# A change to a kernel

A Trainium2 kernel in raw Bass. Each change is traced through the code before it is run; then its result is given, and at the end why.

## The inputs

From the reference program:

~~~python
D_MODEL = 1024
BATCH = 1
SEQ = 512
DEPTH = 1
MEM_LEN = 256
POOL_WINDOWS = (2, 4, 8, 16)
POOL_GROUPS = 4
POOL_GROUP_DIM = D_MODEL // 8
POOL_DIM = POOL_GROUPS * POOL_GROUP_DIM
MLA_HEADS = 8
QK_NOPE_DIM = 128
QK_ROPE_DIM = 64
V_HEAD_DIM = 128
Q_LORA_RANK = 384
KV_LORA_RANK = 256
MLA_V_DIM = MLA_HEADS * V_HEAD_DIM
ROPE_THETA = 10000.0
Q_BLOCK = 128
XATTN_HEADS = 4
XATTN_HEAD_DIM = 128
XATTN_DIM = XATTN_HEADS * XATTN_HEAD_DIM
N_BRANCHES = 3
IN_SPLIT_SIZES = (POOL_DIM, Q_LORA_RANK, KV_LORA_RANK, QK_ROPE_DIM, XATTN_DIM, N_BRANCHES * D_MODEL)
D_IN = sum(IN_SPLIT_SIZES)
N_GROUPS = 4
EXPERTS_PER_GROUP = 8
N_EXPERTS = N_GROUPS * EXPERTS_PER_GROUP
TOP_K = 2
D_EXPERT = D_MODEL // 4
MOE_BLOCK = 128
RMS_EPS = 1e-6
NEG_INF = -1e30
DEPTH_2 = 2
HEAD_DIM = 64
A_Q_HEADS = 8
A_KV_HEADS = 2
WINDOW = 128
B_HEADS = 8
WIN_ROWS = 8
WIN_COLS = 16
QCOLS = 16
KCOLS = QCOLS + WIN_COLS
C_Q_HEADS = 8
C_KV_HEADS = 2
A_Q = A_Q_HEADS * HEAD_DIM
BRANCH_WIDTH = A_Q
def setup_inputs(seed=0):
    out = dict(first_inputs(seed))
    for name, value in second_inputs(seed + 1).items():
        if name != "x":
            out[name + "_2"] = value
    return out
def setup_inputs(seed=0):
    import zlib
    import numpy as np
    out = dict(_drawn_inputs(seed))
    spreads = {}
    factors = {'gate_b': 3.481,
     'q_norm_g': 3.494,
     'mem_norm_g': 3.924,
     'b_router_group': 5.914,
     'b_router_expert': 4.364,
     'ffn1_norm_2': 4.73,
     'mix_norm_2': 8.0,
     'sink_a_2': 8.0,
     'rpb_b_2': 6.037,
     'qnorm_c_2': 8.0,
     'knorm_c_2': 8.0,
     'ffn2_norm_2': 4.974,
     'final_norm_2': 2.728}
    for name, (base, spread) in spreads.items():
        noise = np.random.default_rng([zlib.crc32(name.encode()), seed]).standard_normal(out[name].shape)
        drawn = base * np.exp(spread * noise) if base else spread * noise
        out[name] = __import__('jax').numpy.asarray(drawn.astype(out[name].dtype))
    for name, factor in factors.items():
        out[name] = (out[name] * factor).astype(out[name].dtype)
    return out
~~~

## The kernel

This version passes the check below. Parts that the changes do not touch are left out, as marked.

~~~python
import math
from contextlib import ExitStack, contextmanager
import numpy as np
import concourse.bass as bass
from concourse import mybir
F32 = mybir.dt.float32
F32R = mybir.dt.float32r
I32 = mybir.dt.int32
ALU = mybir.AluOpType
ACT = mybir.ActivationFunctionType
AX = mybir.AxisListType
P = 128
# ... lines 13 to 20 left out
N_ACC = 4
# ... lines 22 to 29 left out
GATE, UP, DOWN = "gate", "up", "down"
PLAN = []
for _g, _units in enumerate(GROUPS):
# ... lines 33 to 39 left out
EXIT_BANKS = (0, 2, 1, 3)
EXIT_CHUNKS = [2 * _b + _c for _b in EXIT_BANKS for _c in range(2)]
# ... lines 42 to 60 left out
BRANCH_CHUNKS = 4
# ... lines 62 to 70 left out
for _name, _n in (("ident", P), ("ones", P), ("pairs", P), ("rot64", P),
# ... lines 72 to 90 left out
class Tally:
# ... lines 92 to 109 left out
    def acc(self, b=None):
        if b is None:
# ... lines 112 to 114 left out
    def loop(self, eng, times, first=0, **per):
        per = {(("acc", int(k[3:])) if k.startswith("acc") else k): v for k, v in per.items()}
        assert per["panel"] % 2 == 0, "a loop's body takes panels from both slots alike"
        before = dict(self.n)
# ... lines 119 to 148 left out
BASE_STEPS = EXPERTS // 2
LAST_O = OVERFLOW // 2 - 1
LATE_STEPS = (BASE_STEPS - 1, STEPS - 1)
LATE_BANKS = (2, 6)
NONE = 1024.0
E_COLS = PANEL * P
W_COLS = 2 * E_COLS
PARTS = 3
class Step:
    def __init__(self, M, scores, lo, hi, turns, values, scale, mode="plain", table=None, head=None,
                 opens=False, closes=False, to=None, sink=None):
        self.M, self.scores, self.lo, self.hi, self.turns, self.values = M, scores, lo, hi, turns, values
# ... lines 161 to 173 left out
class Pair:
    def __init__(self, M, query, keys, n, tiles, out, table=None, sink=None, opens=True, closes=True, to=None, late=False,
# ... lines 176 to 178 left out
        self.table, self.sink, self.opens, self.closes, self.to, self.late = table, sink, opens, closes, to, late
# ... lines 180 to 193 left out
def build(nc, mem, x, meta, positions, tables, g1, g2, tab, w8, wp, wexp, y, rows_in, rows_out):
# ... lines 195 to 199 left out
    with ctx:
        X = sb("X", [P, DC, L])
        at = nc.sbuf_base
        h_hi = sb("h_hi", [P, DC, L], F32R)
        e_h_hi = nc.alloc_sbuf_tensor_at("e_h_hi", [P, 2 * W_COLS], F32, offset=at)
        at = nc.sbuf_base
        h_lo = sb("h_lo", [P, DC, L], F32R)
        e_h_lo = nc.alloc_sbuf_tensor_at("e_h_lo", [P, 2 * W_COLS], F32, offset=at)
        at = nc.sbuf_base
# ... lines 209 to 212 left out
        at = nc.sbuf_base
# ... lines 214 to 217 left out
        at = nc.sbuf_base
        merged = sb("merged", [P, DC, L])
# ... lines 220 to 222 left out
        at = nc.sbuf_base
# ... lines 224 to 227 left out
        at = nc.sbuf_base
        w_hi = sb("w_hi", [P, 2, PANEL * P], F32R)
        e_w_hi = nc.alloc_sbuf_tensor_at("e_w_hi", [P, W_COLS], F32, offset=at)
        at = nc.sbuf_base
# ... lines 232 to 234 left out
        at = nc.sbuf_base
# ... lines 236 to 241 left out
        at = nc.sbuf_base
# ... lines 243 to 246 left out
        at = nc.sbuf_base
# ... lines 248 to 252 left out
        at = nc.sbuf_base
# ... lines 254 to 256 left out
        at = nc.sbuf_base
# ... lines 258 to 260 left out
        at = nc.sbuf_base
# ... lines 262 to 275 left out
        ps = ctx.enter_context(nc.psum_tensor("ps", [P, 2 * N_ACC, BANK], F32))
        def table(name):
            return const[:, COLUMNS[name][0]:COLUMNS[name][0] + COLUMNS[name][1]]
        ident, ones, pairs = table("ident"), table("ones"), table("pairs")
# ... lines 280 to 305 left out
        acc_full = [sem(f"acc_full{i}") for i in range(N_ACC)]
# ... lines 307 to 374 left out
        late_lo_done = sem("late_lo_done")
# ... lines 376 to 399 left out
        summed = sem("summed")
# ... lines 401 to 410 left out
        def keys_between(lo, hi):
            return lambda h: kv[rows_of_head(h), L + lo:L + hi]
        def grouped_pairs(kind, meta=True):
# ... lines 414 to 416 left out
            for j in range(4):
                for i in range(4):
# ... lines 419 to 427 left out
                    pairs.append(Pair(
# ... lines 429 to 433 left out
                        late=j == 3, turns=turns))
            if not meta:
                return pairs
            last = 1 if windowed else 4
            n = P * last
            pairs.append(Pair(
                4 * META, lambda h: aux_flat[rows_of_head(h), META_QUERIES:META_QUERIES + P],
                [(keys_between(0, META + P), 0)] if windowed else everything,
                n + META, [FIRST_TILE + k for k in range(last)] + [META_TILE],
                lambda h, at: ps[rows_of_head(h), 2 * ACC_T + 1, at:at + 4 * META],
                table=(lambda h: near) if windowed else None,
                sink=(lambda h: 8 + h) if windowed else None, to="meta", late=True,
# ... lines 446 to 524 left out
        def stretch(tile, at, n=E_COLS):
# ... lines 526 to 534 left out
        late_hi, late_lo = ([tile[:, half, :] for tile in (w_hi, w_lo)] for half in range(2))
        late_at = [stretch(hid_hi, PARTS * W_COLS, SEQ), stretch(hid_lo, PARTS * W_COLS, SEQ)]
        h_rows = x_rows + y_rows
        x_cols = [stretch(aux, 0), p_all[:, 0:E_COLS], o_x_cols[:, :]]
        picked = [[stretch(merged, E_COLS * i) for i in range(4)], x_rows + x_cols[0:2]]
# ... lines 540 to 599 left out
        def v_halves(m, first=False):
# ... lines 601 to 631 left out
        def _(pe):
# ... lines 633 to 645 left out
            def pair(hi, lo, j, n, at=0):
                return hi[:, j, at:at + n], lo[:, j, at:at + n]
            def high_then_low(b, n, weights, acts, low):
                last = len(weights) - 1
                for k, ((wh, _), parts) in enumerate(zip(weights, acts)):
                    for i, v in enumerate(parts):
# ... lines 652 to 654 left out
                for k, ((_, wl), (ah, _)) in enumerate(zip(weights, acts)):
                    for bank, at, m in halves(n):
                        ins = pe.matmul(ps[:, 2 * b + bank, 0:m], wl, ah[:, at:at + m], start=False, stop=k == last)
                ins.then_inc(acc_full[b], 1)
            def product(b, n, weights, acts, ready=None):
                last = len(weights) - 1
                for k, ((wh, wl), (ah, al)) in enumerate(zip(weights, acts)):
                    if ready is not None:
                        pe.wait_ge(ready[0], ready[1] + k + 1)
                    for i, (u, v) in enumerate(((wh, ah), (wh, al), (wl, ah))):
                        for bank, at, m in halves(n):
                            ins = pe.matmul(ps[:, 2 * b + bank, 0:m], u, v[:, at:at + m],
                                            start=(k == 0 and i == 0), stop=(k == last and i == 2))
                ins.then_inc(acc_full[b], 1)
            def turn_values(vT, tiles, b=None):
                pe.wait_ge(raw_q, T.next("raw"))
                b = take(b)
                for t, (at, _) in enumerate(tiles):
                    ins = pe.transpose(ps[:, 2 * b + t // 4, P * (t % 4):P * (t % 4 + 1)], vT[:, at:at + P], ident)
                ins.then_inc(acc_full[b], 1)
# ... lines 675 to 679 left out
            def norm_sum(n, src=None, b=None):
                pe.wait_ge(sums_ready, T.next("sums"))
                b = take(b)
                src = merged[:, 0, :] if src is None else src
                for bank, at, m in halves(n):
                    ins = pe.matmul(ps[:, 2 * b + bank, 0:m], ones, src[:, at:at + m], start=True, stop=True)
                ins.then_inc(acc_full[b], 1)
            def small(lhs, rhs, n, b=None):
# ... lines 688 to 691 left out
                ins.then_inc(acc_full[b], 1)
            def linear(n, acts, ready=None, b=None):
                if ready is None:
# ... lines 695 to 701 left out
            def attention(steps):
                pe.wait_ge(q_ready, T.next("q"))
                def scores(t):
# ... lines 705 to 708 left out
                    last_of = {col: i for i, (_, _, col) in enumerate(s.scores)}
                    seen = set()
                    for i, (lhs, rhs, col) in enumerate(s.scores):
# ... lines 712 to 714 left out
                    ins.then_inc(acc_full[b], 1)
                def turn(t):
# ... lines 717 to 720 left out
                    for m, col in enumerate(s.turns):
                        ins = pe.transpose(out[:, P * m:P * (m + 1)], slots[:, t % (AHEAD + 1), col:col + P], ident)
                    ins.then_inc(acc_full[ACC_T], 1)
                def sum_values(t):
# ... lines 725 to 730 left out
                    for col, row, n, tiles, starts, stops in s.values:
                        for m, v in enumerate(tiles):
                            ins = pe.matmul(out[:, col:col + n], v, pT[:, t % 2, m, row:row + n],
                                            start=starts and m == 0, stop=stops and m == len(tiles) - 1)
                    if s.closes:
                        ins.then_inc(acc_full[ACC_O], 1)
# ... lines 737 to 747 left out
            def paired_attention(pairs, shape, begun=None):
# ... lines 749 to 752 left out
                def scores(t):
# ... lines 754 to 758 left out
                    for k, (keys, col) in enumerate(s.keys):
# ... lines 760 to 766 left out
                def turn(t, h):
# ... lines 768 to 773 left out
                    for m, col in enumerate(s.turns):
                        ins = pe.transpose(turned_of(shape, h)[:, P * m:P * (m + 1)],
                                           slot_of(shape, t, h)[:, col:col + P], ident)
                    ins.then_inc(p_turned, 1)
                def values(t):
# ... lines 779 to 788 left out
                    last = len(s.tiles) - 1
                    for m, tile in enumerate(s.tiles):
                        for h in range(2):
                            pe.matmul(s.out(h, result), vb_flat[:, P * tile + 64 * h:P * tile + 64 * h + 64],
                                      p_tiles(shape, t, h)[:, P * m:P * m + s.M], start=m == 0, stop=m == last)
                    pe.wait_ge(p_inverse, inverted + t + 1)
                    for h in range(2):
                        ins = pe.matmul(s.out(h, spread_to), inverse_of(t, h).to_broadcast([P, 64]), ident[:, 0:s.M],
                                        start=True, stop=True)
                    if s.closes:
                        ins.then_inc(acc_full[ACC_T if s.to == "meta" else ACC_O], 1)
                def coming(t):
                    if t < len(pairs):
                        if begun is not None and pairs[t].late:
# ... lines 803 to 806 left out
                if begun is not None:
                    begun()
                for t in range(len(pairs)):
                    if t == 0 or lead == 1:
                        coming(t + 1)
                    if begun is not None and t == 0:
# ... lines 813 to 825 left out
                if begun is not None:
                    T.next("q")
            def merge(n, o_at, deep, written=None, at=0):
                chunks = 2 * BRANCH_CHUNKS if deep else BRANCH_CHUNKS
                acts = [pair(hid_hi, hid_lo, o_at + k, n, at) for k in range(chunks)]
                written = written or (acc_free[ACC_O], T.now(("acc", ACC_O)) + 1)
                with T.loop(pe, 2, **(MERGE8 if deep else MERGE4)):
                    for two in range(2):
# ... lines 834 to 845 left out
            def out_proj(n):
                ready = (merged_ready, T.now("merged"))
                T.next("merged", DC)
                second = operand[0] is hid_hi
# ... lines 850 to 857 left out
            def sum_of(first, n, of, b):
# ... lines 859 to 862 left out
                ins.then_inc(acc_full[b], 1)
# ... lines 864 to 869 left out
            for two in range(2):
                T.turn = 0
                linear(SEQ, h_all(SEQ), x_written if two == 0 else None)
                linear(SEQ, h_all(SEQ))
                if two == 0:
                    sum_of(DC, MEM, mem_squares, 3)
                for hd in range(2):
                    linear(MEM, mn, mem_parts if two == 0 and hd == 0 else None)
# ... lines 878 to 925 left out
            for k in range(DC):
# ... lines 927 to 929 left out
                for i, (u, v) in enumerate(((wh, ah), (wh, al), (wl, ah))):
                    ins = pe.matmul(ps[0:n, 2 * b, :], u, v, start=(k == 0 and i == 0), stop=(k == DC - 1 and i == 2))
            ins.then_inc(acc_full[b], 1)
# ... lines 933 to 936 left out
            ins.then_inc(acc_full[b_sums], 1)
            pe.wait_ge(acc_free[b], T.n[("acc", b)] + 1)
            b = take()
            for t in range(4):
                ins = pe.transpose(ps[:, 2 * b, n * t:n * (t + 1)], logits_turned[:, P * t:P * (t + 1)], ident[0:n, 0:n])
            ins.then_inc(acc_full[b], 1)
            for t in range(4):
                take(t)
                for c in range(DC):
                    ins = pe.transpose(acc_flat(t)[:, P * c:P * (c + 1)], X[:, c, META + P * t:META + P * (t + 1)], ident)
                ins.then_inc(acc_full[t], 1)
# ... lines 948 to 954 left out
            ins.then_inc(acc_full[b], 1)
# ... lines 956 to 960 left out
            ins.then_inc(acc_full[b], 1)
# ... lines 962 to 965 left out
            ins.then_inc(acc_full[b], 1)
            def turn_x(s):
# ... lines 968 to 970 left out
                for c in range(DC):
                    ins = pe.transpose(acc_flat(0)[:, P * c:P * (c + 1)], x_rows[s % 2][:, P * c:P * (c + 1)], ident)
# ... lines 973 to 988 left out
            def turn_a(of):
                for f in range(2):
                    ins = pe.transpose(ps[:, 6, P * f:P * (f + 1)], of[:, P * f:P * (f + 1)], ident)
                return ins
            def gate_up(n, i):
                if i == 0:
                    pe.wait_ge(x_ready, place(n) + 1)
                    if n > 1:
                        pe.wait_ge(a_done, n - 1)
                for e in range(2):
                    pe.wait_ge(e_in[n % 2][PARTS * e + i], 16 * (n // 2) + 16)
                up_half(2 + n % 2, i, x_cols[n % 2], [e_w[n % 2][e][i] for e in range(2)]).then_inc(up_used, 1)
            def turn(n):
                pe.wait_ge(a_done, n + 1)
                if n % 2:
                    pe.wait_ge(a_ready, n)
                elif n:
                    pe.wait_ge(o_ready, n // 2)
                turn_a(e_act[n % 2]).then_inc(a_turned, 1)
            def down(n):
                late = n == BASE_STEPS - 1
                pe.wait_ge(a_ready, n + 1)
                if n and not late:
                    pe.wait_ge(y_row, place(n))
                for e in range(2):
                    pe.wait_ge(e_in[n % 2][PARTS * e + 2], 16 * (n // 2) + 16)
                down_rows(a_cols[n % 2], [e_w[n % 2][e][2] for e in range(2)], LATE_BANKS[0] if late else 4).then_inc(down_used, 1)
            def o_gate_up(m, i):
                if i == 0:
                    pe.wait_ge(x_ready, o_place(m) + 1)
                    if m:
                        pe.wait_ge(o_done, m)
                for e in range(2):
                    pe.wait_ge(*o_loaded(m, e, i))
                up_half(7, i, x_cols[2], [o_weights(m, e, i) for e in range(2)]).then_inc(o_used, 1)
            def o_turn(m):
                pe.wait_ge(o_done, m + 1)
                pe.wait_ge(a_ready, 2 * m + 2)
                turn_a(o_act).then_inc(o_turned, 1)
            def o_down(m):
                pe.wait_ge(o_ready, m + 1)
                if m < LAST_O:
                    pe.wait_ge(y_row, o_place(m))
                for e in range(2):
                    pe.wait_ge(*o_loaded(m, e, 2))
                down_rows(o_cols, [o_weights(m, e, 2) for e in range(2)], LATE_BANKS[1] if m == LAST_O else 4).then_inc(down_used, 1)
            for b in range(N_ACC):
                pe.wait_ge(acc_free[b], T.n[("acc", b)] + 1)
            for b in range(N_ACC):
                pe.wait_ge(acc_free[b], T.n[("acc", b)] + 1)
            turn_x(0)
            for m in range(OVERFLOW // 2):
                n = 2 * m
                gate_up(n, 0)
                if m:
                    o_gate_up(m - 1, 1)
                gate_up(n, 1)
                if m == 0:
                    turn_x(1)
                gate_up(n + 1, 0)
                if m:
                    o_turn(m - 1)
                    turn_x(o_place(m))
                    o_down(m - 1)
                turn(n)
                if m == 0:
                    turn_x(o_place(m))
                elif n + 2 < BASE_STEPS:
                    turn_x(place(n + 2))
                down(n)
                if m == 0:
                    turn_x(place(n + 2))
                gate_up(n + 1, 1)
                o_gate_up(m, 0)
                if m == LAST_O:
                    o_gate_up(m, 1)
                turn(n + 1)
                if n + 3 < BASE_STEPS:
                    turn_x(place(n + 3))
                down(n + 1)
            o_turn(m)
            o_down(m)
            for b in range(N_ACC):
# ... lines 1072 to 1098 stand in the diff
                pe.wait_ge(squares, 2 * DC + at + 1)
                sq = last_squares(c)
                pe.matmul(ps[0:P // 2, 2 * b, :], ones[:, 0:P // 2], sq[:, META:L], start=at == 0, stop=at == DC - 1)
                pe.matmul(ps[upper, 2 * b, :], joint_weight[:, c:c + 1].to_broadcast([P, P // 2]), sq[:, META:L],
                          start=at == 0, stop=at == DC - 1)
                ins = pe.matmul(ps[upper, 2 * b + 1, 0:META], ones[:, 0:P // 2], sq[:, 0:META], start=at == 0, stop=at == DC - 1)
            ins.then_inc(acc_full[b], 1)
            pe.wait_ge(joint_ready, 1)
            b = take(2)
            pe.matmul(ps[:, 2 * b, :], ones, joint_sum, start=True, stop=True).then_inc(acc_full[b], 1)
            def unit_pair(number, n, first, behind):
                m = n // 2
                step = number // PAIRS
                kind, _, j = PLAN[number % PAIRS]
                deep = deep_of(number)
                late = kind == DOWN and j == 0
                made = 3 * (units_ready(number) - 1)
                held = late or first
                early = deep - 1 if held else deep
                def begun(i):
                    if i == A11:
                        if first:
                            pe.wait_ge(acc_free[0], T.now(("acc", 0)) + 1)
                            pe.wait_ge(b_ready, 3 * QUAD * step + 9)
                        if number == 0:
                            pe.matmul(ps[:, W_BANK, 0:m], ident, const[:, 0:m], start=True, stop=True)
                        if number > 1:
                            pe.wait_ge(corner_taken, 4 * (number - 1))
                        if late:
                            pe.wait_ge(hid_ready, made)
                    if i == S1:
                        if first:
                            pe.wait_ge(acc_free[1], T.now(("acc", 1)) + 1)
                        if number:
                            pe.wait_ge(corner_taken, 4 * (number - 1) + C22 + 1)
                    if i == S2:
                        pe.wait_ge(w_begun, number + 1)
                    if i == S3:
                        pe.wait_ge(q_begun, number + 1)
                    if i == A22:
                        pe.wait_ge(v_added, number + 1)
                    pe.wait_ge(pair_hi, 7 * number + i + 1)
                    for k in range(early):
                        part(i, k, hi_at(number, i), False, PRODUCTS[i].opens and k == 0)
                        part(i, k, hi_at(number, i), True)
                    by, count = PRODUCTS[i].low
                    if by == "pool":
                        pe.wait_ge(pair_lo_pool, 4 * number + count)
                    else:
                        pe.wait_ge(pair_lo_dve, 3 * number + count)
                    for k in range(early):
                        ins = part(i, k, lo_at(number, i), False, False, k == deep - 1)
                    return ins
                def ended(i):
                    third = {A11: 1, S1: 1, S2: 2, A12: 3, S3: 2, S4: 3, A22: 3}[i]
                    if late:
                        pe.wait_ge(hid_ready, made + third)
                    else:
                        pe.wait_ge(b_ready, 3 * QUAD * step + 9 + third)
                    part(i, early, hi_at(number, i), False)
                    part(i, early, hi_at(number, i), True)
                    return part(i, early, lo_at(number, i), False, False, True)
                def part(i, k, weights, low, opening=False, last=False):
                    one = PRODUCTS[i]
                    if kind == DOWN:
                        acts = hidden(number, k, one.acts, 1, m, low)
                    else:
                        acts = (fast_lo if low else fast_hi)[:, k, one.acts * m:(one.acts + 1) * m]
                    return pe.matmul(ps[:, bank_of(number, one.bank), 0:m], weights[:, P * k:P * (k + 1)], acts, start=opening,
                                     stop=last, skip_group_check=held or not one.opens)
                if held:
                    begun(A11)
                    begun(S1)
                    ended(A11).then_inc(product_done, 1)
                    ended(S1).then_inc(product_done, 1)
                else:
                    begun(A11).then_inc(product_done, 1)
                    begun(S1).then_inc(product_done, 1)
                if behind is not None:
                    behind()
                for i in (S2, A12, S3, S4, A22):
                    ins = begun(i)
                    if held:
# ... lines 1182 to 1194 left out
            def mixer(n, at, taken):
# ... lines 1196 to 1198 left out
                for kind in "abc":
                    if kind == "b":
                        with T.loop(pe, 2, **(PAIRED_LOOP if meta else CLOSING_LOOP)):
                            for c in range(2):
# ... lines 1203 to 1206 left out
                                pe.transpose(ps[:, 2 * b, 0:P], t32[:, 0, 0:P], ident).then_inc(acc_full[b], 1)
                                linear(L, h_all(L))
                                b = take()
                                for m in range(8):
                                    ins = pe.transpose(acc_flat(b)[:, P * m:P * (m + 1)],
                                                       v_blocks[:, P * m:P * (m + 1)], ident)
                                ins.then_inc(acc_full[b], 1)
                                pe.wait_ge(q_ready, T.next("q"))
                                paired_attention(blocked_pairs(meta), BLOCKED_B)
                    else:
                        def head_sums():
# ... lines 1218 to 1222 left out
                            ins.then_inc(acc_full[b], 1)
                        def query_sums(j):
# ... lines 1225 to 1233 left out
                            ins.then_inc(acc_full[b], 1)
# ... lines 1235 to 1268 left out
        def _(act):
# ... lines 1270 to 1274 left out
            def full(b=None):
                b, k = T.acc(b)
                act.wait_ge(acc_full[b], k)
# ... lines 1278 to 1285 left out
            def norm(n, n_squares=0, src=None, of=D, to_h=False, to=None):
# ... lines 1287 to 1291 left out
                root(b, as_acc(t32[:, 1, 0:n], n) if to is None else to, n, of)
# ... lines 1293 to 1296 left out
            def attention(steps, kind, base=0):
                def exps(t):
# ... lines 1299 to 1303 left out
                    out = slots[0:s.M, at, s.lo:s.hi]
                    if s.mode == "plain":
                        act.activation(out, score_bank(t)[0:s.M, s.lo:s.hi], ACT.Exp, bias=top,
# ... lines 1307 to 1330 left out
            def paired_attention(pairs, shape):
                base, turned = T.now("p_max"), T.now("p_turned")
                def exp(t, h):
# ... lines 1334 to 1336 left out
                    out = slot_of(shape, t, h)[0:s.M, 0:s.n + (s.sink is not None)]
# ... lines 1338 to 1365 left out
            def merge(n, deep, branch=None):
                with T.loop(act, 2, **(MERGE8 if deep else MERGE4)) as i:
                    def gate(d, use):
# ... lines 1369 to 1371 left out
                        if branch is None:
# ... lines 1373 to 1377 left out
                    for two in range(2):
                        if deep:
                            for one in range(2):
                                use = last_of_panel()
                                last_of_panel()
                                gate(2 * two + one, use)
                        else:
                            uses = [last_of_panel(), last_of_panel()]
                            for one in range(2):
                                gate(2 * two + one, uses[one])
# ... lines 1388 to 1489 left out
            def late_high(late):
                act.wait_ge(down_used, STEPS - 1 + late)
                if late == 0:
                    act.wait_ge(late_share_ready, 1)
                for half in range(2):
                    act.activation(late_hi[late][:, BANK * half:BANK * (half + 1)], ps[:, LATE_BANKS[late] + half, :], ACT.Copy,
                                   scale=late_share[:, late:late + 1]).then_inc(late_hi_done, 1)
            def weigh_picked(t):
                act.wait_ge(picked_in[t], 32)
                for first in exit_parts(picked[0][t], t):
# ... lines 1500 to 1557 left out
            def hidden_high(number, part, m):
                u, (v, count) = unit_pair_of(number), VARIANTS[part]
                if part == 0:
# ... lines 1561 to 1563 left out
                else:
                    act.wait_ge(t_rest, 2 * u + part)
# ... lines 1566 to 1603 left out
            def ffn(step, n=L, chunk=None, load_layer=None):
                m = n // 2
                def chunk_begun(number, row):
                    act.wait_ge(corner_taken, 4 * number + (C21 if row else C12) + 1)
                    if chunk is not None:
# ... lines 1609 to 1617 left out
                for i, (kind, g, j) in enumerate(PLAN):
# ... lines 1619 to 1622 left out
                    late = before == UP and kind == DOWN
                    if late:
# ... lines 1625 to 1628 left out
                    if first:
# ... lines 1630 to 1632 left out
                        if load_layer is not None:
                            act.dma_start(p2[:, :], g2[load_layer, :, :]).then_inc(layer_in, 16)
                    if late:
# ... lines 1636 to 1640 left out
                    if before == UP and not late:
# ... lines 1642 to 1663 left out
                    if before == UP and not late:
# ... lines 1665 to 1669 left out
                    if before == UP and not late:
# ... lines 1671 to 1688 left out
            def mixer(layer, n, at):
                meta = n == L
                for kind in "abc":
# ... lines 1692 to 1708 left out
                    else:
# ... lines 1710 to 1723 left out
                        def swap(c, b=None):
                            m, first = (n, at) if c else (L, 0)
                            src = t32[:, c % 3, first:L] if b is None else acc(b, m)
                            for to in range(4):
                                rows_to, rows_from = slice(32 * to, 32 * to + 32), slice(32 * (to ^ 1), 32 * (to ^ 1) + 32)
                                out = swapped_at[rows_to, c, first:L]
                                act.activation(out if b is None else as_acc(out, m), src[rows_from], ACT.Copy).then_inc(swapped, 1)
# ... lines 1731 to 1764 left out
            def squared(at):
                for c in EXIT_CHUNKS[at:at + 2]:
# ... lines 1767 to 1816 left out
        def _(ve):
            T = Tally()
            def full(b=None):
                b, k = T.acc(b)
                ve.wait_ge(acc_full[b], k)
# ... lines 1822 to 1828 left out
            def two_parts(hi, lo, value, signal):
                ve.tensor_scalar(hi, value, 1.0, None, ALU.mult)
                settle()
                ve.tensor_tensor(lo, value, hi.bitcast(F32), ALU.subtract).then_inc(signal, 1)
            def norm_tail(n, src, gain, chunks, write):
# ... lines 1834 to 1837 left out
                for c in range(chunks):
# ... lines 1839 to 1842 left out
            def to_parts(hi, lo, n):
                def write(c, v, g, r):
# ... lines 1845 to 1847 left out
                    two_parts(hi(c), lo(c), y, h_ready)
# ... lines 1849 to 1855 left out
            def norm_of_summed(n, src, gain, write, layer=None):
                ve.drain().then_inc(sums_ready, 1)
                if layer is not None:
                    ve.wait_ge(layer_in, layer)
                norm_tail(n, src, gain, DC, write)
            def sum_squares(total, tmp, parts):
                ve.tensor_tensor(total, parts[0], parts[0], ALU.mult)
                for part in parts[1:]:
                    ve.tensor_tensor(tmp, part, part, ALU.mult)
# ... lines 1865 to 1867 left out
            def small_tail(b, k, r, src, gain, at, chunks):
# ... lines 1869 to 1872 left out
                for c in range(chunks):
# ... lines 1874 to 1909 left out
            def turn_sum(v, tmp, n, outs, cos=None, at=0):
                ve.tensor_tensor(v, v, cs[:, 0, at:at + n] if cos is None else cos, ALU.mult)
# ... lines 1912 to 1915 left out
            def attention(steps, kind, base=0):
                def first(t):
# ... lines 1918 to 1923 left out
                    if s.mode == "plain":
                        ve.tensor_reduce(stat_max, scores[:, s.lo:s.hi], AX.X, ALU.max)
# ... lines 1926 to 1929 left out
                    ve.tensor_tensor_reduce(out[:, s.lo:s.hi], scores[:, s.lo:s.hi], s.table, -s.scale, 3.0e38,
                                            ALU.add, ALU.min, stat_max).then_inc(max_ready, 1)
                    ve.drain().then_inc(acc_free[b], 1)
                def second(t):
# ... lines 1934 to 1943 left out
                    out = slots[0:s.M, at, s.lo:s.hi]
# ... lines 1945 to 1962 left out
            def paired_attention(pairs, shape, where, begun=None, later=None):
                scored, turned, exped, kept = T.now("p_scores"), T.now("p_turned"), T.now("p_exp"), T.now("p_spread")
                def first(t, h):
# ... lines 1966 to 1978 left out
                    if s.sink is not None:
# ... lines 1980 to 2014 left out
                if begun is not None:
                    begun()
                for t in range(len(pairs)):
# ... lines 2018 to 2026 left out
                    if later is not None and t == 1:
# ... lines 2028 to 2035 left out
                last = len(pairs) - 1
                if pairs[last - 1].closes:
                    finish(last - 1)
                    settle()
                weigh_out(last)
                finish(last)
# ... lines 2042 to 2045 left out
            def merge(n, deep, first, into, at=0, opens=False, between=()):
                by = at
                behind = list(between)
                def quarter(i):
# ... lines 2050 to 2057 left out
                    def up(d, g):
# ... lines 2059 to 2076 left out
                        if into:
                            settle()
                            hi, lo = (hid_hi, hid_lo) if first else (h_hi, h_lo)
                            two_parts(hi[at], lo[at], merged[at], merged_ready)
                    for two in range(2):
                        if deep:
                            for one in range(2):
                                up(2 * two + one, gate(2 * two + one))
                        else:
                            g = [gate(2 * two), gate(2 * two + 1)]
                            for one in range(2):
                                up(2 * two + one, g[one])
# ... lines 2089 to 2112 left out
            def route():
# ... lines 2114 to 2172 left out
                for slot, one in enumerate((one_1, one_2)):
# ... lines 2174 to 2216 left out
                two = both.rearrange("p (s n) -> p s n", s=2)
                tt(two, picks.rearrange("p (s n) -> p s n", s=2), D.unsqueeze(1).to_broadcast([P, 2, per * EXPERTS]), ALU.mult)
# ... lines 2219 to 2294 left out
            def parts_of(n, src, gain, hi, lo, in_):
                def lo_part(c):
                    ve.wait_ge(normed_hi, uses[c])
                    ve.tensor_tensor(lo(c), t32[:, 2 * (c % 2), 0:n], hi(c).bitcast(F32), ALU.subtract).then_inc(h_ready, 1)
# ... lines 2299 to 2347 left out
            for part in (c1, c2, c3):
                ve.scalar_tensor_tensor(ang, turns, -part, ang, ALU.mult, ALU.add)
# ... lines 2350 to 2473 left out
            for late, step in enumerate(LATE_STEPS):
                for t in range(4):
                    ve.tensor_scalar(late_at[late][:, P * t:P * (t + 1)], route_table("count"), float(P * t),
# ... lines 2477 to 2502 left out
            def late_low(late):
                for half in range(2):
                    ve.wait_ge(late_hi_done, 2 * late + half + 1)
                    cols = slice(BANK * half, BANK * (half + 1))
                    ve.scalar_tensor_tensor(late_lo[late][:, cols], ps[:, LATE_BANKS[late] + half, :], late_share[:, late:late + 1],
                                            late_hi[late][:, cols].bitcast(F32), ALU.mult, ALU.subtract).then_inc(late_lo_done, 1)
            def sum_picked(t):
                both = zip(exit_parts(picked[0][t], t), exit_parts(picked[1][t], t))
                for half, (first, second) in enumerate(both):
                    ve.wait_ge(weighed, t + half + 1)
                    ve.scalar_tensor_tensor(first, second, share[:, 4 + t:5 + t], first, ALU.mult, ALU.add).then_inc(summed, 1)
# ... lines 2514 to 2546 left out
            def hidden_low(number, part, m):
                (v, count), k = VARIANTS[part], PLAN[number % PAIRS][2]
                ve.wait_ge(hid_hi_done, 3 * unit_pair_of(number) + part + 1)
# ... lines 2550 to 2570 left out
            def operand_parts(k, high, m, v, between=None):
                operand_variants(high, m, v)
                if between is not None:
# ... lines 2574 to 2617 left out
            def ffn(step, n, ended):
# ... lines 2619 to 2624 left out
                def chunk_ended(d):
                    if step == CHAINED:
                        operand_lows(d // 2, d % 2, m, v_staged(m))
                    elif ended is not None:
                        ended(d)
                for i, (kind, g, j) in enumerate(PLAN):
# ... lines 2631 to 2633 left out
                    late = before == UP and kind == DOWN
# ... lines 2635 to 2641 left out
                    if late:
# ... lines 2643 to 2647 left out
                    if late:
# ... lines 2649 to 2659 left out
                    if before == UP and not late:
# ... lines 2661 to 2683 left out
                    if before == UP and not late:
# ... lines 2685 to 2695 left out
                    if before == UP and not late:
# ... lines 2697 to 2712 left out
            def mixer(n, at, number):
# ... lines 2714 to 2720 left out
                for kind in "abc":
# ... lines 2722 to 2837 left out
                    def chunks(to):
# ... lines 2839 to 2858 left out
                    paired_attention(grouped_pairs(kind, meta), GROUPED_A if kind == "a" else GROUPED_C, chunks, values,
# ... lines 2860 to 2918 left out
            def invert_final(half):
                ve.wait_ge(acc_free[final_root[0]], final_root[1] + 1)
                part = last_root[:, SEQ // 2 * half:SEQ // 2 * (half + 1)]
                ve.reciprocal(part, part)
# ... lines 2923 to 2938 left out
        def _(pool):
# ... lines 2940 to 2984 left out
            def squares(step, number, n):
                for d, _ in enumerate(chunks_of(number), 2 * PLAN[number % PAIRS][2]):
# ... lines 2987 to 3054 left out
            for step in range(2 * LAYERS):
                number = PAIRS * step
                m = SEQ // 2 if step == 2 * LAYERS - 1 else HALF
                for i, (kind, g, j) in enumerate(PLAN):
# ... lines 3059 to 3086 left out
        def _(sp):
            T = Tally()
            for half in range(2):
                chunks = slice(DC // 2 * half, DC // 2 * (half + 1))
                sp.dma_start(X[:, chunks, META:L], x[:, chunks, :]).then_inc(x_in[half], 16)
# ... lines 3092 to 3104 left out
            def load_pair(number):
# ... lines 3106 to 3109 left out
                else:
                    for half, tile in enumerate((merged[:, 6:8, :], cs[:, :, :])):
# ... lines 3112 to 3145 left out
            for t in range(4):
                for slot in range(2):
                    at = SEQ * slot + P * t
                    sp.dma_start(picked[slot][t], rows_out[at:at + P, :]).then_inc(picked_in[t], 16)
            sp.wait_ge(summed, 5)
# ... lines 3151 to 3153 left out
            for step in range(2 * LAYERS):
                number = PAIRS * step
                for i, (kind, g, j) in enumerate(PLAN):
# ... lines 3157 to 3180 left out
    at = 0
# ... lines 3182 to 3187 left out
def constant_tables():
    t = np.zeros((P, N_COLUMNS), np.float32)
    def put(name, a):
        at, n = COLUMNS[name]
        t[0:a.shape[0], at:at + n] = a
    p = np.arange(P)
    put("ident", np.eye(P))
# ... lines 3195 to 3216 left out
    after = np.where(p[None, :] <= p[:, None], 0, NEG)
    put("causal", np.concatenate([np.zeros((P, SEQ - P)), after], axis=1))
    before = np.where(p[None, :] >= p[:, None], 0, NEG)
# ... lines 3220 to 3236 left out
def weight_stream(a):
# ... lines 3238 to 3255 left out
    for two in range(2):
        for h in (2 * two, 2 * two + 1):
            panel(cols(w_in, x_at + P * h, DC))
        for h in (2 * two, 2 * two + 1):
# ... lines 3260 to 3297 left out
    for l in range(LAYERS):
# ... lines 3299 to 3301 left out
        def two_heads(at, j, within=np.arange(64)):
# ... lines 3303 to 3305 left out
        at = {"a": 0, "b": 768, "c": 2304}
        gates = 3072
        for n, kind in enumerate("abc"):
# ... lines 3309 to 3334 left out
def laid_out(a):
# ... lines 3336 to 3341 left out
    which = []
    for b in (0, 1, 3):
        row, col, key_row, key_col = (v.reshape([-1 if i == at else 1 for at in range(4)]) for i, v in enumerate((
# ... lines 3345 to 3348 left out
        at = np.where(seen, (2 * WIN_COLS - 1) * (key_row - row + 7) + off, 15 * (2 * WIN_COLS - 1))
        at = np.broadcast_to(at, (8, WIN_COLS, 8, KEY_COLS)).reshape(P, BLOCK_KEYS)
        last_row = np.full((P, KEY_COLS), 15 * (2 * WIN_COLS - 1))
        last_row[:, BLOCK_META[b]:BLOCK_META[b] + META] += 1
        which.append(np.concatenate([at, last_row], axis=1))
    which = np.concatenate(which, axis=1)
# ... lines 3355 to 3389 left out
~~~

## The check

Each version is built for the chip and then run in the instruction-level simulator with its race detector on. The run must end, and the outputs must be finite and agree with the reference within bounds. A version can fail by a data race, a semaphore race, a deadlock, NaN or inf, wrong values, a read of memory that it has not written, or a refusal by the build. The simulator fills memory that was never written with NaN and refuses most reads of bytes that still belong to an earlier tile.

## Change 1, to the kernel above

~~~diff
--- before.py
+++ after.py
@@ -1072,27 +1072,43 @@
                 take(b)
             pe.wait_ge(y_row, STEPS - 2)
             pe.wait_ge(x_ready, STEPS)
-            def turn_picked(t, half):
-                pe.wait_ge(summed, t + 1 + (half if t == 3 else 0))
-                for c in EXIT_CHUNKS[4 * half:4 * half + 4]:
+            def late_rows(chunks, units=(0, 1), first=False):
+                for c in chunks:
+                    for late in units:
+                        for part in (late_hi[late], late_lo[late]):
+                            ins = pe.matmul(ps[:, c, :], part[:, P * c:P * (c + 1)], late_at[late], start=first and part is late_hi[late],
+                                            stop=late == 1 and part is late_lo[late])
+                return ins
+            def add_picked(t, chunks):
+                for c in chunks:
+                    ins = pe.matmul(ps[:, c, P * t:P * (t + 1)], picked[0][t][:, P * c:P * (c + 1)], ident, start=False, stop=True,
+                                    skip_group_check=True)
+                return ins
+            def turn_picked(t, chunks):
+                for c in chunks:
                     pe.matmul(ps[:, c, P * t:P * (t + 1)], picked[0][t][:, P * c:P * (c + 1)], ident, start=t == 0, stop=False,
                               is_transpose=True)
-            def late_rows(c):
-                for late, (hi, lo) in enumerate(zip(late_hi, late_lo)):
-                    for part in (hi, lo):
-                        ins = pe.matmul(ps[:, c, :], part[:, P * c:P * (c + 1)], late_at[late], start=False, stop=late == 1 and part is lo)
-                return ins
-            for t in range(3):
-                turn_picked(t, 0)
+            opening_four, third, fourth = EXIT_CHUNKS[0:4], EXIT_CHUNKS[4:6], EXIT_CHUNKS[6:8]
+            pe.wait_ge(late_lo_done, 2)
+            late_rows(opening_four, units=(0,), first=True)
+            for t in range(2):
+                pe.wait_ge(summed, t + 1)
+                add_picked(t, opening_four)
+                turn_picked(t, third)
             pe.wait_ge(late_lo_done, 4)
-            for t in range(3):
-                turn_picked(t, 1)
-            for half in range(2):
-                turn_picked(3, half)
-                for c in EXIT_CHUNKS[4 * half:4 * half + 4]:
-                    ins = late_rows(c)
-                    if c % 2:
-                        ins.then_inc(acc_full[c // 2], 1)
+            for t in range(2):
+                turn_picked(t, fourth)
+            late_rows(opening_four, units=(1,))
+            pe.wait_ge(summed, 3)
+            add_picked(2, opening_four)
+            turn_picked(2, EXIT_CHUNKS[4:8])
+            pe.wait_ge(summed, 4)
+            for two in (opening_four[0:2], opening_four[2:4]):
+                add_picked(3, two).then_inc(acc_full[two[0] // 2], 1)
+            pe.wait_ge(summed, 5)
+            for two in (third, fourth):
+                turn_picked(3, two)
+                late_rows(two).then_inc(acc_full[two[0] // 2], 1)
             b = take(0)
             upper = slice(P // 2, P)
             for at, c in enumerate(EXIT_CHUNKS):
~~~

### Trace

**Step 1. The diff, in order.**
- `turn_picked(t, half)` becomes `turn_picked(t, chunks)` and loses its own `summed` wait.
- `late_rows(c)` becomes `late_rows(chunks, units, first)`. It writes whole banks `ps[:, c, :]` from `late_hi`, `late_lo` and `late_at`, with an optional `start`.
- `add_picked` is new. It is a plain matmul of `picked[0][t]` by `ident`, accumulating into 128 columns of bank c with `skip_group_check=True`.
- The chunk lists are named `opening_four`, `third` and `fourth`.
- The schedule is rewritten: waits on `late_lo_done` at 2 and 4, waits on `summed` at 1 to 5, and increments of `acc_full[c // 2]`.

**Step 2. Chunk lists.** `EXIT_BANKS = (0, 2, 1, 3)` gives `EXIT_CHUNKS = [0, 1, 4, 5, 2, 3, 6, 7]`. So `opening_four` is 0, 1, 4, 5, `third` is 2, 3 and `fourth` is 6, 7. `LATE_BANKS = (2, 6)` puts late unit 0 in banks 2 and 3, and late unit 1 in banks 6 and 7.

**Step 3. Is unit 0 complete at `late_lo_done` 2?** ACT's `late_high(0)` raises `late_hi_done` to 1 and 2, one per half. DVE's `late_low(0)` waits for 1, then 2, and raises `late_lo_done` once per half. For the value 2 to mean unit 0, `late_low(0)` must run before `late_low(1)`; the calls are left out. ACT's thresholds, `down_used` at `STEPS - 1 + late`, make unit 0 available first, which fits. With that order, 2 means all 1024 columns of `late_hi[0]` and `late_lo[0]` are written, and both readers of banks 2 and 3 have finished. One engine raises this semaphore, so the wait at 2 has no rival increment.

**Step 4. Is `late_at[0]` written by then?** It is written in DVE's `for late, step in enumerate(LATE_STEPS)` block, above the late code in that engine's stream. The Trainium skill says VectorE's queue is strict FIFO. The `late_lo_done` increments come from later DVE instructions, so waiting for 2 covers it as waiting for 4 did.

**Step 5. Are banks 0, 1, 4 and 5 free for the earlier write?** Formerly `summed` at 1 preceded the first write; now `late_lo_done` at 2 does. The kept waits are `y_row` at `STEPS - 2` and `x_ready` at `STEPS`, after the `take(b)` calls. Banks 4 and 5 received every `down_rows` output except the two late ones, and `down(n)` relies on `y_row` for reuse of that pair; `STEPS - 2` counts all non-late rows. Banks 0 and 1 received `turn_x`, whose products `x_ready` counts. These waits free the four banks without `summed`.

**Step 6. Banks 2, 3, 6 and 7.** `turn_picked(0, third)` writes banks 2 and 3 after `late_lo_done` 2; their last readers, `late_high(0)` and `late_low(0)`, are done by Step 3. `turn_picked(t, fourth)` writes banks 6 and 7 only after `late_lo_done` 4, which covers `late_high(1)` and `late_low(1)`. Could PE write bank 6 while ACT still reads it? The wait at 4 stands directly above that loop, and nothing earlier in the new code names chunk 6 or 7.

**Step 7. Accumulation in the opening four, bank 0.** The first matmul is `late_hi[0]` with `start=True` (`first and part is late_hi[late]`; the tuple holds the same objects, so the identity test holds). It clears the bank's bits and writes all 512 columns. `late_lo[0]` adds. `add_picked(0)` adds columns 0:128 and `add_picked(1)` adds 128:256. Unit 1 then adds high and low over 512 columns with `start=False`. `add_picked(2)` and `add_picked(3)` add 256:384 and 384:512. Every bit has been set by the opening matmul, so each later write adds. Each column block receives its picked tile once and four late products.

**Step 8. Does `add_picked` compute the transpose?** A matmul gives `lhsT.T @ rhs`. With picked `[tokens, 128]` stationary and `ident` moving, the result is `[128, tokens]`, the same orientation as the transpose. `merged` is F32, as is PSUM; `norm_sum` already multiplies a `merged` slice by an F32 table, so the operand kind is in use. A transpose would not have been right here, since a transposing write does not serve as an add; the plain matmul is used instead.

**Step 9. Chunks 2, 3, 6 and 7.** In bank 2, t=0 has `start=True` and clears the whole bank's bits; t=1, 2 and 3 write fresh columns with the bits clear. `late_rows(two)` then adds both units, with `first` false, so no `start`. t=2 comes through `EXIT_CHUNKS[4:8]`, which is 2, 3, 6, 7. Each column is written once before the late adds, as in the old order.

**Step 10. Group checks.** `late_rows(opening_four, units=(0,))` leaves `stop` false; unit 1's low part stops it. Between them stand `add_picked` calls with `stop=True` and `skip_group_check=True`. Would that stop close the group and make unit 1's unskipped `start=False` a refusal? The Trainium skill says `last_mm` has no observable effect on hardware. The flag is legal, since `unit_pair` uses it, but how the check tracks a skipped stop inside an open group is not printed. No printed line shows a refusal; this remains the residual risk.

**Step 11. Waits on `summed`.** `sum_picked` raises it by `t + half + 1`'s steps: one per tile for t=0 to 2 and two for t=3, matching SP's wait for 5. Old code: tile 3 needed 4 for its first four exit chunks and 5 for the rest. New code: 1, 2 and 3 precede tiles 0, 1 and 2; 4 precedes `add_picked(3, ...)` on chunks 0, 1, 4, 5; 5 precedes `turn_picked(3, two)` on the others. Every removed inner wait has its replacement.

**Step 12. Signals.** `add_picked(3, [0, 1])` returns chunk 1's matmul and raises `acc_full[0]`; `[4, 5]` raises `acc_full[2]`. `third` raises `acc_full[1]` and `fourth` raises `acc_full[3]`. That is one increment each in the old order 0, 2, 1, 3. The Trainium skill says matmuls complete in program order, so each covers the earlier writes to its pair of banks.

**Step 13. Could the new wait order deadlock?** PE raises nothing between the first and last late waits in the old code either, before `acc_full[0]`. The old code needed `summed` at 4 and `late_lo_done` at 4 before its first signal; the new code needs the same two. Everything it waits for before that signal was already reachable without it. `summed` 5 is needed only after `acc_full[0]` and `acc_full[2]`, while the old code waited for it after the same two. No cycle arises.

**Step 14. Weighing.** The riskiest new access is the early write to banks 0 to 5 before unit 1 is evacuated; `pe.wait_ge(late_lo_done, 2)` with the kept `y_row` and `x_ready` waits closes it. The sums, bits and signals agree with the old version. What remains is the check's treatment of the skipped stop and the unseen call order on DVE. The forecast is a pass.

Verdict before the run: it passes the check (chance of passing: 83 in 100).

### Result

The version passed the check. It also gave the right result on a Trainium2 chip.

## Why change 1 passed

A near version failed with a data race:

~~~text
RaceCondition: Single-core race (core 0)
WRITE(merged) without proper synchronization with prior op READ(merged) which is PE instruction #3221, but this WRITE is only synchronized with PE instructions through #3204.
Prior Instruction I-3406 :  PE Matmult out=[dt.float32@ps_set+3072:[[4096, 128], [1, 128]]] in=[dt.float32@const_set:[[522, 128], [1, 128]], dt.float32@merged_set+768:[[4224, 128], [1, 128]]] start_tensor_calc=False stop_tensor_calc=True tile_size=(128, 128) tile_position=(0, 0) 
[cut]
~~~

From that version to this one (the hunks that bear on the fault; one other is left out):

~~~diff
--- before.py
+++ after.py
@@ -1084,21 +1085,29 @@
                                     skip_group_check=True)
                 return ins
-            early, held = ([c for c in EXIT_CHUNKS if (c // 2 == LATE_BANKS[1] // 2) == last] for last in (False, True))
-            late_rows(0, early)
-            late_rows(1, early)
-            for t in range(3):
+            def turn_picked(t, chunks):
+                for c in chunks:
+                    pe.matmul(ps[:, c, P * t:P * (t + 1)], picked[0][t][:, P * c:P * (c + 1)], ident, start=t == 0, stop=False,
+                              is_transpose=True)
+            opening_four, third, fourth = EXIT_CHUNKS[0:4], EXIT_CHUNKS[4:6], EXIT_CHUNKS[6:8]
+            pe.wait_ge(late_lo_done, 2)
+            late_rows(opening_four, units=(0,), first=True)
+            for t in range(2):
                 pe.wait_ge(summed, t + 1)
-                add_picked(t, early[:4])
+                add_picked(t, opening_four)
+                turn_picked(t, third)
+            pe.wait_ge(late_lo_done, 4)
+            for t in range(2):
+                turn_picked(t, fourth)
+            late_rows(opening_four, units=(1,))
+            pe.wait_ge(summed, 3)
+            add_picked(2, opening_four)
+            turn_picked(2, EXIT_CHUNKS[4:8])
             pe.wait_ge(summed, 4)
-            for at in range(0, 4, 2):
-                add_picked(3, early[at:at + 2]).then_inc(acc_full[early[at] // 2], 1)
+            for two in (opening_four[0:2], opening_four[2:4]):
+                add_picked(3, two).then_inc(acc_full[two[0] // 2], 1)
             pe.wait_ge(summed, 5)
-            for two in (early[4:], held):
-                if two is held:
-                    late_rows(0, held)
-                    late_rows(1, held)
-                for t in range(4):
-                    ins = add_picked(t, two)
-                ins.then_inc(acc_full[two[0] // 2], 1)
+            for two in (third, fourth):
+                turn_picked(3, two)
+                late_rows(two).then_inc(acc_full[two[0] // 2], 1)
             b = take(0)
             upper = slice(P // 2, P)
~~~

The change most easily breaks at the time of PE's last read of `merged`. `picked[0]` is four stretches of `merged`, and another operation writes `merged` later.

The near version failed there. The READ is at `merged_set+768` and its output at `ps_set+3072`: column 768 is chunk 6 of tile 0, and 3072 / 512 is bank 6. That is the first `add_picked(t, two)` of `held`, which follows three `acc_full` signals: those of `early[0:2]`, `early[2:4]` and `early[4:]`.

Counting matmuls back from #3221 gives eight `late_rows`, then eight adds on chunks 2 and 3, so #3204 is the last `add_picked(3, early[2:4])`. That likely is the `acc_full[2]` signal, if waits carry no number. The WRITE is ordered only up to it; its own code is not printed.

In the passing version `turn_picked(t, fourth)` for t of 0 and 1, and `turn_picked(2, EXIT_CHUNKS[4:8])`, put every read of tiles 0 to 2 before the first `then_inc(acc_full[...])`. The old code did the same. Only tile 3 is read after signals: chunks 4 and 5 after the one on `acc_full[0]`, 2 and 3 after `acc_full[2]`, 6 and 7 after `acc_full[1]`. The old code read its chunks 4 and 5 before any signal and its chunks 2, 3, 6 and 7 after `acc_full[2]`, so some of these reads moved later; the pass shows that no later write races with them.

The rule comes from the message: a write must be synchronized with the prior read. The skill page on TensorE adds that matmuls complete in program order, so a signal covers only what was issued up to it.

The trace in hindsight. The forecast was right, but the near version's risk was not closed. Steps 11 to 13 checked `summed`, the signals and the deadlock; none asked who writes `merged` after `acc_full`, and Step 14 named the PSUM banks as riskiest. Step 12 listed the signal order, from which the check could have followed.

Step 8's "a transposing write does not serve as an add" goes too far: the skill page says this of 1- and 2-byte elements, and `merged` is F32. Step 3 rested on the left-out call order of `late_low`. Step 11's count per tile rested on the left-out `exit_parts`.

The pass settles Step 10's doubt: the check accepts the skipped stop inside the open group.

To carry over. When matmuls that read a reused SBUF buffer are reordered around completion signals, check that each read still comes before the signal on which a later writer of that buffer relies.
